# A change to a kernel

A Trainium2 kernel in raw Bass. Each change is traced through the code before it is run; then its result is given, and at the end why.

## The inputs

From the reference program:

~~~python
D_MODEL = 1024
BATCH = 1
SEQ = 256
DEPTH = 1
CHUNK = 64
GLA_HEADS = 4
GLA_DK = 64
GLA_DV = 128
GLA_GATE_RANK = 16
GLA_TAU = 16.0
ATT_HEADS = 8
ATT_DH = 64
IDX_HEADS = 8
IDX_DH = 32
TOPK_MAX = 256
Q_BLOCK = CHUNK
REL_BUCKETS = 32
REL_MAX_DIST = 128
N_GROUPS = 4
EXPERTS_PER_GROUP = 8
N_EXPERTS = N_GROUPS * EXPERTS_PER_GROUP
EXPERT_TOPK = 2
D_EXPERT = 128
EPS = 1e-6
GLA_QK_W = GLA_HEADS * GLA_DK
GLA_V_W = GLA_HEADS * GLA_DV
ATT_W = ATT_HEADS * ATT_DH
IDX_Q_W = IDX_HEADS * IDX_DH
SPLITS = (GLA_QK_W, GLA_QK_W, GLA_V_W, GLA_V_W, GLA_GATE_RANK, ATT_W, ATT_W, ATT_W, IDX_Q_W, IDX_DH, IDX_HEADS, D_MODEL, D_MODEL)
D_IN = 2 * GLA_QK_W + 2 * GLA_V_W + GLA_GATE_RANK + 3 * ATT_W + IDX_Q_W + IDX_DH + IDX_HEADS + 2 * D_MODEL
DEPTH_2 = 2
N_A_LAYERS = DEPTH_2 // 2
N_B_LAYERS = DEPTH_2 - N_A_LAYERS
D_FF = 2816
D_RNN = 1344
N_LRU_BLOCKS = 16
LRU_BLOCK = D_RNN // N_LRU_BLOCKS
CONV_WIDTH = 4
LRU_C = 8.0
N_HEADS = 16
HEAD_DIM = 64
Q_BLOCK_2 = 128
def setup_inputs(seed=0):
    out = dict(first_inputs(seed))
    for name, value in second_inputs(seed + 1).items():
        if name != "x":
            out[name + "_2"] = value
    return out
def setup_inputs(seed=0):
    import zlib
    import numpy as np
    out = dict(_drawn_inputs(seed))
    spreads = {}
    factors = {'g_gla': 4.161,
     'g_q': 8.0,
     'g_k': 8.0,
     'b_re': 8.0,
     'rg_b_a_2': 21.656,
     'rg_b_x_2': 8.0,
     'rel_bias': 3.267,
     'b_rg': 6.391,
     'ffn1_post_g_2': 2.727,
     'ffn2_post_g_2': 3.395,
     'kv_norm_g_2': 2.914}
    for name, (base, spread) in spreads.items():
        noise = np.random.default_rng([zlib.crc32(name.encode()), seed]).standard_normal(out[name].shape)
        drawn = base * np.exp(spread * noise) if base else spread * noise
        out[name] = jnp.asarray(drawn.astype(out[name].dtype))
    for name, factor in factors.items():
        out[name] = (out[name] * factor).astype(out[name].dtype)
    return out
~~~

## The kernel

This version passes the check below. Parts that the changes do not touch are left out, as marked.

~~~python
from contextlib import ExitStack
import numpy as np
import concourse.bass as bass
from concourse import mybir
F32 = mybir.dt.float32
F32R = mybir.dt.float32r
I32 = mybir.dt.int32
ALU = mybir.AluOpType
ACT = mybir.ActivationFunctionType
AX_X = mybir.AxisListType.X
P = 128
D = 1024
T = 256
NT = T // P
KT = D // P
CH = 64
EPS = 1e-6
RING = 6
# ... lines 19 to 25 left out
DENSE, VISITS = 2, 5
# ... lines 27 to 50 left out
        lo, hi = CONST[name]
# ... lines 52 to 85 left out
class Plan:
# ... lines 87 to 95 left out
    def step(self, i):
# ... lines 97 to 99 left out
PLAN = Plan()
# ... lines 101 to 109 left out
PLAN.phase("ffn0", ffn_flags(FT))
# ... lines 111 to 121 left out
HID0 = {"ffn0": H_MOE, "ffn1": H_MOE + FT, "ffn2": H_MOE + 2 * FT, "ffn3": H_MOE + 3 * FT}
# ... lines 123 to 125 left out
def two_blocks(nc, A, consts, out):
    with ExitStack() as ctx:
# ... lines 128 to 135 left out
        ps = ctx.enter_context(nc.psum_tensor("ps", [P, 8, 512], F32))
# ... lines 137 to 171 left out
        norm_tr = sem("norm_tr")
# ... lines 173 to 176 left out
        norm_hi = sem("norm_hi")
# ... lines 178 to 339 left out
        XT = {n: (xT_hi, xT_lo) for n in range(9)}
# ... lines 341 to 358 left out
        SPREAD = {"ffn0": 2, "ffn1": 4, "ffn3": 8}
        LEAD = {"ffn0": 3, "ffn1": 3, "ffn2": 1, "ffn3": 3}
# ... lines 361 to 369 left out
        ffn_w = {
            "ffn0": (A["ffn1_w_gate_2"][0], A["ffn1_w_up_2"][0], A["ffn1_w_down_2"][0]),
# ... lines 372 to 389 left out
        def _(sp):
# ... lines 391 to 409 left out
            def feed_forward(ph, n):
# ... lines 411 to 416 left out
                def step(f, last=False):
# ... lines 418 to 430 left out
                else:
                    step(0)
                    step(1)
# ... lines 434 to 479 left out
            feed_forward("ffn0", FT)
# ... lines 481 to 566 left out
        @block.tensor
        def _(pe):
            def mm3(o, a_hi, a_lo, b_hi, b_lo, start, stop):
                pe.matmul(o, a_hi, b_hi, start=start, stop=False)
                pe.matmul(o, a_hi, b_lo, start=False, stop=False)
                return pe.matmul(o, a_lo, b_hi, start=False, stop=stop)
            zeros = con[:, CONST["adm"][0] + P:CONST["adm"][0] + 2 * P]
            def keep_warm(n, bank, add_zeros=False, cols=T):
                for _ in range(n):
                    pe.matmul(ps[:, bank, 0:cols], zeros if add_zeros else ident, con[:, 0:cols], start=not add_zeros,
                              stop=not add_zeros)
            WARM = {1: (2, 2, 8), 2: (0, 0, 0), 3: (2, 2, 0), 4: (2, 3, 2), 5: (2, 3, 2), 8: (2, 3, 2)}
            def norm_group(n, t, g):
                if n == 0:
                    pe.wait_ge((x_in, sig("x1_in"))[t], 16)
                elif n < 3:
                    pe.wait_ge(x_part, X_PART[n] + t)
                    pe.wait_ge(x_ready, X_AT[n] - 1 + t)
                elif g == 0 and n != 6:
                    pe.wait_ge(x_part, X_PART[n] + t)
                else:
                    pe.wait_ge(x_ready, X_AT[n] - 1 + t)
# ... lines 589 to 595 stand in the diff
                for g in range(2):
                    norm_group(n, t, g)
            def norm(n):
                for t in range(NT):
                    norm_tile(n, t)
                if n in WARM:
                    keep_warm(WARM[n][2], 3)
            def spread(n, bank):
                pe.wait_ge(norm_diag, 2 * RB_AT[n])
                for t in range(NT):
                    m = pe.matmul(ps[:, bank, t * P:(t + 1) * P], C("ones"), diag[:, t, :], start=True, stop=True)
                m.then_inc(sig("rb_ps"), 1)
            def token_major(i, bank, k0, kn, cw, first, last, kslot=None, xT=(xT_hi, xT_lo)):
                s = i % RING
                pe.wait_ge(lo_done, i + 1)
                hi, lo = slot_view(w_hi, s, kn, cw), slot_view(w_lo, s, kn, cw)
                for k in range(kn):
                    ks = (k0 + k) if kslot is None else kslot + k
                    for t in range(NT):
                        c = slice(t * P, (t + 1) * P)
                        m = mm3(bank(t), xT[0][:, ks, c], xT[1][:, ks, c], hi[:, k, :], lo[:, k, :],
                                first and k == 0, last and k == kn - 1)
                m.then_inc(used, PLAN.step(i))
            def chunk(i, bank, cw, xT=(xT_hi, xT_lo)):
                for k0, kn in k_groups(cw):
                    token_major(i, bank, k0, kn, cw, k0 == 0, k0 + kn == KT, xT=xT)
                    i += 1
                return i
            def channel_major(s, o, step, xT=(xT_hi, xT_lo)):
                hi, lo = slot_view(w_hi, s, KT, P), slot_view(w_lo, s, KT, P)
                for k in range(KT):
                    m = mm3(o, hi[:, k, :], lo[:, k, :], xT[0][:, k, :], xT[1][:, k, :], k == 0, k == KT - 1)
                m.then_inc(used, step)
            def channel_major_wide(s, bank, step, both):
                hi, lo = slot_view(w_hi, s, KT, P), slot_view(w_lo, s, KT, P)
                o = ps[:, bank, :].rearrange("p (a t) -> p a t", a=2)
                for k in range(KT - 1):
                    pe.matmul(o, hi[:, k, :], both[:, :, k, :], start=k == 0, stop=False)
                for k in range(KT):
                    pe.matmul(ps[:, bank, 0:T], lo[:, k, :], both[:, 0, k, :], start=False, stop=False)
                m = pe.matmul(o, hi[:, KT - 1, :], both[:, :, KT - 1, :], start=False, stop=True)
                m.then_inc(used, step)
            def first_pair(n, i, outs, steps, fill=None):
                views = [(slot_view(w_hi, (i + z) % RING, KT, P), slot_view(w_lo, (i + z) % RING, KT, P)) for z in range(2)]
                x_hi, x_lo = XT[n]
                if fill:
                    fill(0)
                norm_tile(n, 0)
                if fill:
                    fill(1)
                else:
                    keep_warm(WARM[n][1], 7)
                if not fill:
                    for z in range(2):
                        pe.wait_ge(lo_done, i + z + 1)
                for g in range(2):
                    norm_group(n, 1, g)
                if fill:
# ... lines 654 to 668 stand in the diff
                        for k in range(KT):
                            pe.matmul(outs[z], lo[:, k, :], x_hi[:, k, :], start=False, stop=False)
                pe.wait_ge(xT_ready, 4 * (n + 1))
                for z, (hi, lo) in enumerate(views):
                    for k in range(KT):
                        m = pe.matmul(outs[z], hi[:, k, :], x_lo[:, k, :], start=False, stop=k == KT - 1)
                    m.then_inc(used, steps[z])
            def feed_forward(ph, n, between, after_second=None, both=xT_both, norm_n=None):
                b = PLAN.start[ph]
                c0 = HID0[ph]
                def up(f, i, par, between=None):
                    s = (b + 3 * par) % RING
                    pe.wait_ge(lo_done, i + 1)
                    channel_major_wide(s, 4 + par, 1, both)
                    if between:
                        between()
                    pe.wait_ge(lo_done, i + 2)
                    channel_major_wide((s + 1) % RING, 6 + par, 1, both)
                def up_narrow(i, par, step):
                    s = (b + 3 * par) % RING
                    xT = (both[:, 0], both[:, 1])
                    pe.wait_ge(lo_done, i + 1)
                    channel_major(s, ps[:, 4 + par, 0:T], 1, xT)
                    pe.wait_ge(lo_done, i + 2)
                    channel_major((s + 1) % RING, ps[:, 6 + par, 0:T], step, xT)
                def down_part(s, par, t, h, first, last):
                    c = slice(t * P, (t + 1) * P)
                    r = slice(h * WID, (h + 1) * WID)
                    return mm3(ps[:, 2 * t + h, :], hid_hi[:, par, c], hid_lo[:, par, c],
                               w_hi[:, s, r], w_lo[:, s, r], first, last)
                def down(hc, i, par, first, last, s=None):
                    if s is None:
                        s = (b + 3 * (1 - par) + 2) % RING
                    pe.wait_ge(hid_ready, hc)
                    pe.wait_ge(lo_done, i + 1)
                    for t in range(NT):
                        for h in range(2):
                            m = down_part(s, par, t, h, first, last)
                    m.then_inc(used, 1)
                if LEAD[ph] == 3:
                    def one_up(i, bank):
                        pe.wait_ge(lo_done, i + 1)
                        channel_major_wide(i % RING, bank, 1, both)
                    first_pair(norm_n, b, (ps[:, 0, 0:T], ps[:, 1, 0:T]), (1, PLAN.step(b + 1)))
                    between()
                    one_up(b + 3, 5)
                    one_up(b + 4, 7)
                    one_up(b + 5, 4)
                    one_up(b + 6, 6)
                    down(c0 + 1, b + 7, 0, True, False, s=(b + 7) % RING)
                    down(c0 + 2, b + 8, 1, False, False, s=(b + 8) % RING)
                    one_up(b + 9, 5)
                    one_up(b + 10, 7)
                    down(c0 + 3, b + 11, 0, False, False, s=(b + 11) % RING)
                else:
                    up_narrow(b, 0, PLAN.step(b + 1))
                    up(1, b + 3, 1, between)
                    after_second()
                    down(c0 + 1, b + 5, 0, True, False)
                with pe.Fori(4 if LEAD[ph] > 1 else 2, n - 2, 2) as f:
                    for par in range(2):
                        up(None, f * 3 + (b + 3 * par), par)
                        down(f + (c0 + par), f * 3 + (b + 3 * par + 2), 1 - par, False, False)
                f = n - 2
                up(None, f * 3 + b, 0)
                down(f + c0, f * 3 + b + 2, 1, False, False)
                up_narrow(f * 3 + b + 3, 1, 1)
                s0, s1 = (b + 3 * n - 1) % RING, (b + 3 * n) % RING
                pe.wait_ge(hid_ready, c0 + n - 1)
                pe.wait_ge(lo_done, b + 3 * n)
                for h in range(2):
# ... lines 740 to 754 left out
                    token_major(i, lambda t: ps[:, 2 * (c % 2) + t, :], k0, 2, WID, k0 == 0, k0 == 6)
            def index_scores(t):
                keys = (t + 1) * P
                for g in range(4):
                    r = slice(32 * g, 32 * g + 32)
                    for u in range(2):
                        m = pe.matmul(ps[:, 4 + g, u * T:u * T + keys], qiT[r, u, t * P:(t + 1) * P], kiT[r, 0:keys],
                                      start=True, stop=True)
                m.then_inc(sig("idx_ps"), 1)
            def qk_transposes(z, bank):
                for a4 in range(4):
                    for t in range(NT):
                        c0 = (C_QB, C_KB)[z] + a4 * P
                        m = pe.transpose(ps[:, bank + a4 // 2, (a4 % 2) * 256 + t * P:(a4 % 2) * 256 + (t + 1) * P],
                                         proj[:, t, c0:c0 + P], ident)
                m.then_inc(sig("tr2"), 1)
            norm_tile(0, 0)
            norm_tile(0, 1)
            keep_warm(1, 0, cols=P)
            def opening(t, i, x, w, stop=False):
                k0, kn = A_KS[i]
                v = slot_view(w, i, kn, A_W)
                for k in range(kn):
# ... lines 778 to 784 stand in the diff
            pe.wait_ge(xT_ready, 2)
            for i in (0, 1):
                opening(0, i, xT_lo, w_hi)
# ... lines 788 to 794 stand in the diff
            pe.wait_ge(hi_done, 3)
            for t in range(NT):
                opening(t, 2, xT_hi, w_hi)
            opening(0, 2, xT_lo, w_hi)
            pe.wait_ge(xT_ready, 4)
            for i in (0, 1):
                opening(1, i, xT_lo, w_hi).then_inc(used, 1)
            opening(1, 2, xT_lo, w_hi)
            pe.wait_ge(lo_done, 3)
            opening(0, 2, xT_hi, w_lo, True)
            opening(1, 2, xT_hi, w_lo, True).then_inc(used, 1)
            in_pieces(3, 4)
            pe.wait_ge(evicted, 1)
            pe.wait_ge(sig("ki4_ok"), 1)
            for t in range(NT):
                pe.transpose(ps[0:16, 4, t * P:(t + 1) * P], proj[:, t, C_AL:C_AL + 16], ident)
            for a2 in range(2):
                for t in range(NT):
                    pe.transpose(ps[:, 6, (2 * a2 + t) * P:(2 * a2 + t + 1) * P],
                                 proj[:, t, C_QI + a2 * P:C_QI + (a2 + 1) * P], ident)
            for t in range(NT):
                m = pe.transpose(ps[:, 7, t * P:(t + 1) * P], ki4[:, t, :], ident)
# ... lines 817 to 926 left out
            def branch(j, blocks=(0, 1)):
# ... lines 928 to 930 left out
                bank = ((2, 0), (6, 4))[z][h]
                x_hi, x_lo = ((og_hi, og_lo), (xT_hi, xT_lo))[z]
# ... lines 933 to 935 left out
                for k in blocks:
                    for t in range(NT):
                        c = (slice(None), 4 * z + k0 + k, slice(t * P, (t + 1) * P))
                        m = mm3(ps[:, bank + t, :], x_hi[c], x_lo[c], hi[:, k, :], lo[:, k, :], k0 + k == 0, k0 + k == 3)
                if 1 in blocks:
                    m.then_inc(used, PLAN.step(i))
# ... lines 942 to 1001 left out
                out_half(k, 0)
            for k in (5, 6, 7):
                out_part(k, 1, 0)
            for g in range(2):
                norm_group(1, 0, g)
            for k in (5, 6, 7):
                out_part(k, 1, 1)
            def routed(k, xT, w, start, stop):
                return pe.matmul(ps[0:36, 2, 0:T], w[:, k, :], xT[:, k, :], start=start, stop=stop)
            def moe_begin():
                b = PLAN.start["moe"]
                views = [(slot_view(w_hi, (b + z) % RING, KT, P), slot_view(w_lo, (b + z) % RING, KT, P)) for z in range(2)]
                keep_warm(WARM[1][1], 7)
                for g in range(2):
                    norm_group(1, 1, g)
                keep_warm(WARM[1][2], 3)
                pe.wait_ge(sig("wr_ok"), 1)
                for z in range(2):
                    pe.wait_ge(lo_done, b + z + 1)
                def rounded(g):
                    for z, (hi, lo) in enumerate(views):
                        for k in range(4 * g, 4 * g + 4):
# ... lines 1024 to 1031 stand in the diff
                        rounded(0)
                pe.wait_ge(xT_ready, 8)
                for k in range(KT):
                    m = routed(k, xT_lo, wr_hi, False, k == KT - 1)
                m.then_inc(sig("router_ps"), 1)
                rounded(1)
                logit_transposes()
                for z, (hi, lo) in enumerate(views):
                    for k in range(KT):
                        m = pe.matmul(ps[:, z, 0:T], hi[:, k, :], xT_lo[:, k, :], start=False, stop=k == KT - 1)
                    m.then_inc(used, (1, PLAN.step(b + 1))[z])
                def one_up(i, bank):
                    pe.wait_ge(lo_done, i + 1)
                    channel_major(i % RING, ps[:, bank, 0:T], 1)
                one_up(b + 3, 5)
                count_products()
                spread(1, 2)
                one_up(b + 4, 7)
                pe.wait_ge(*nth("place_ok", 1))
                sorted_x(0, 4)
                combine_transposes()
                rank_products()
                pe.wait_ge(hid_mul, 2)
# ... lines 1055 to 1060 left out
                dense_down(0, PLAN.start["moe"] + 5, range(NT)).then_inc(used, PLAN.step(b + 5))
# ... lines 1062 to 1084 left out
            def dense_down(e, i, tokens):
# ... lines 1086 to 1088 left out
                x_hi, x_lo = ((hid_hi[:, 0, :], hid_lo[:, 0, :]), (late_hi[:], late_lo[:]))[e]
                for t in tokens:
                    c = slice(t * P, (t + 1) * P)
                    for h in range(2):
                        r = slice(h * WID, (h + 1) * WID)
                        m = mm3(ps[:, 2 * t + h, :], x_hi[:, c], x_lo[:, c], w_hi[:, s, r], w_lo[:, s, r], e == 0, False)
                return m
            def sorted_x(first, last):
                for k in range(first, last):
                    bank = (4, 6, 5, 7)[k // 2]
                    for t in range(NT):
                        v = x_res[:, t, :].rearrange("p (c k) -> p k c", k=KT)
                        m = pe.matmul(ps[:, bank, (k % 2) * T:(k % 2 + 1) * T], v[:, k, :], place[:, t, :],
# ... lines 1102 to 1104 left out
            def pass_up(i):
# ... lines 1106 to 1111 left out
                x_hi, x_lo = {0: (xs_hi[:, 0], xs_lo[:, 0]), VISITS - 1: (xs_hi[:, 1], xs_lo[:, 1])}.get(
                    v, (xv_hi[:, v % 2], xv_lo[:, v % 2]))
                pe.wait_ge(lo_done, at + 2)
                for k in range(KT):
# ... lines 1116 to 1118 left out
                    m = mm3(ps[:, 4 + par, 0:T].rearrange("p (z c) -> p z c", z=2), x_hi[:, k, :], x_lo[:, k, :],
                            w_hi[:, s:s + 2, c], w_lo[:, s:s + 2, c], k == 0, k == KT - 1)
                m.then_inc(used, 1 + PLAN.step(at + 1))
# ... lines 1122 to 1185 left out
            feed_forward("ffn0", FT, lambda: spread(2, 3), norm_n=2)
# ... lines 1187 to 1243 left out
                g = RG - 1
                pe.wait_ge(sig("rgm_ok"), g + 1)
                for j in range(RN):
                    for h in range(2):
                        m = rg_part(g, j, 0, h)
                        if j == RN - 1:
                            m.then_inc((y_half, y0_done)[h], 1)
                for h in range(2):
                    for j in range(RN):
                        m = rg_part(g, j, 1, h)
                        if h:
                            m.then_inc(used, 1)
                        elif j == RN - 1:
                            m.then_inc(y_half, 1)
            def rg_in(first, last):
                for q in range(first, last + 1):
                    c, k0, kn = RG_PIECES[q]
                    cw = RG_CHUNKS[c][1]
                    if c >= 2 and k0 == 0:
                        pe.wait_ge(evicted, EV_RG + c - 1)
                    token_major(PLAN.start["rgin"] + q, lambda t: ps[:, 2 * (c % 2) + t, 0:cw], k0, kn, cw,
                                k0 == 0, k0 + kn == KT)
# ... lines 1266 to 1273 stand in the diff
                            pe.matmul(ps[:, t, :], xT_hi[:, 2 * q + k, t * P:(t + 1) * P], w[:, k, :],
                                      start=q == 0 and k == 0 and w is views[q][0], stop=False)
            norm_tile(3, 0)
            keep_warm(WARM[3][1], 7)
            rounded(0, 0)
            for g in range(2):
                norm_group(3, 1, g)
            rounded(1, 0)
            rounded(0, 1)
            rounded(1, 1)
            for t in range(NT):
                pe.wait_ge(xT_ready, 4 * 3 + 2 * t + 2)
                for q in range(4):
                    for k in range(2):
                        m = pe.matmul(ps[:, t, :], xT_lo[:, 2 * q + k, t * P:(t + 1) * P], views[q][0][:, k, :],
                                      start=False, stop=q == 3 and k == 1)
                    if t:
                        m.then_inc(used, 1)
            rg_in(4, 4)
            rec_transposes(0)
            rg_in(5, 8)
            rg_gates(0)
# ... lines 1296 to 1461 left out
            for k in (5, 6, 7):
                o_half(k, 0)
            o_half(5, 1)
            for h in range(2):
                for k in (6, 7):
                    o_part(k, 1, h)
            feed_forward("ffn3", FT, lambda: spread(8, 3), norm_n=8)
        @block.scalar
        def _(act):
            ch = [0]
            def link(ins):
                ch[0] += 1
                ins.then_inc(act_chain, 1)
                act.wait_ge(act_chain, ch[0])
            def hi(i, cols=PIECE, parts=P):
                if i >= len(PLAN.real) or not PLAN.real[i]:
                    return
                act.wait_ge(raw_in[i % RING], 16 * PLAN.real[i])
                if i >= RING:
                    act.wait_ge(used, i - RING + 1)
                act.activation(w_hi[0:parts, i % RING, 0:cols], raw[0:parts, i % RING, 0:cols], ACT.Copy)\
                    .then_inc(hi_done, PLAN.step(i))
# ... lines 1484 to 1494 stand in the diff
                act.wait_ge(*(((x_in, sig("x1_in"))[t], 16) if n == 0 else (x_ready, X_AT[n] - 1 + t)))
                act.activation(sq[:, t, :], x_res[:, t, :], ACT.Square, accum_out=s_(S_SSQ + t)).then_inc(norm_ssq, 1)
                act.wait_ge(norm_ssq, R_AT[n] - 1 + t)
                act.activation(s_(S_SQRT + t), s_(S_SSQ + t), ACT.Sqrt, bias=C("eps"), scale=1.0 / D)\
                    .then_inc(norm_sqrt, 1)
            def norm(n, ahead=None):
                if n == 0:
                    act.wait_ge(sig("gain0_in"), 16)
                    act.wait_ge(sig("ident_in"), 16)
                    gained(n, (0, 1))
                    hi(0, 3 * A_W)
                    hi(1, 3 * A_W)
                    gained(n, (2, 3))
                    hi(2, 2 * A_W)
                    hi(3)
                    statistics(n, 0)
                    statistics(n, 1)
                    return
                if n == 1:
                    act.wait_ge(sig("gains_in"), 128)
                if n == 1:
                    statistics(n, 0)
# ... lines 1517 to 1529 left out
            def spread(n, bank):
                act.wait_ge(sig("rb_ps"), RB_AT[n])
                act.activation(rb[:], ps[:, bank, 0:T], ACT.Copy).then_inc(norm_rb, 1)
            def sqrt_table():
                act.activation(s_(S_WARM), C("eps"), ACT.Sqrt)
# ... lines 1535 to 1541 left out
            def feed_forward(ph, n):
# ... lines 1543 to 1565 left out
                with act.Fori(4 if LEAD[ph] > 1 else 2, n - 2, 2) as f:
                    i0 = act.snap(f * 3 + b)
                    h8 = act.snap(f * 8)
                    for par in range(2):
                        for j in range(3):
                            off = 3 * par + 3 + j
                            s = (b + off) % RING
                            fill = 16 * PLAN.real[b + 6 + off]
                            hi_at(s, h8 + (fill - 16), i0 + (off - RING + 1))
# ... lines 1575 to 1584 left out
            def y_squares(j, w, half):
                sqrt_table()
# ... lines 1587 to 1678 left out
            sqrt_table()
# ... lines 1680 to 1720 left out
            def pt_copy(h, src_sg, dst, nbuf, sg, pv_sg, bank, at=0):
# ... lines 1722 to 1724 left out
                act.activation(dst[:, h % nbuf, :], ps[:, bank, 0:384], ACT.Copy).then_inc(sig(sg), 1)
# ... lines 1726 to 1753 left out
            sqrt_table()
# ... lines 1755 to 1775 left out
            def xs_rounded(g):
                act.wait_ge(*nth("xs_ps", g + 1))
                for k in range(4 * g, 4 * g + 4):
                    bank = (4, 6, 5, 7)[k // 2]
                    m = act.activation(xs_hi[:, :, k, :], ps[:, bank, (k % 2) * T:(k % 2 + 1) * T]
# ... lines 1781 to 1794 left out
                act.activation(hid_hi[:, i % 2, 0:P], ps[:, 4 + i % 2, T:T + P], ACT.Copy).then_inc(hid_hi_ok, 1)
            def visit_rounded(v, i):
                for h in range(2):
                    if h and i < NV - 1:
                        act.wait_ge(used, pass_down(i) + 1)
                    else:
                        act.wait_ge(sig("yv_ps"), v + h + 1)
                    act.activation(yv_hi[:, h * WID:(h + 1) * WID], ps[:, 6 + h, :], ACT.Copy).then_inc(sig("yv_hi_ok"), 1)
            def visit_copy(v, z):
                if v == 3 and z == 0:
                    act.wait_ge(used, V + 3 * (15 - DENSE) + 2)
                src, dst = ((xs_hi, xv_hi), (xs_lo, xv_lo))[z]
                if z:
                    act.wait_ge(sig("xs_ok"), 2)
                act.activation(dst[:, v % 2].rearrange("p k c -> p (k c)"),
                               src[:, bass.ds(tiles[v], 1)].rearrange("p t k c -> p (t k c)").bitcast(F32), ACT.Copy)\
                    .then_inc(sig("xv_ok"), 1)
            tiles = {}
            for i, (v, j) in enumerate(PASSES):
                if i > 1 and opens(i - 1):
                    visit_rounded(v - 1, i - 2)
                if i:
                    hidden_rounded(i - 1)
                if i < NV - 1:
                    hi(V + 3 * i + 5)
                act.wait_ge(used, V + 3 * i + 2)
                if i == 0:
                    act.wait_ge(*nth("cw_ok", 1))
                act.wait_ge(hid_mul, DENSE + i - 1)
                act.activation(sil[:, i % 2, 0:P], ps[:, 4 + i % 2, 0:P], ACT.Silu, scale=rv[:, v:v + 1]).then_inc(silu_done, 1)
                for q in (V + 3 * i + 6, V + 3 * i + 7):
                    if i < NV - 1:
                        hi(q)
                if i == 0:
                    act.wait_ge(*nth("ctl_ok", 1))
                    for u in (1, 2, 3):
                        tiles[u] = act.value_load(ctl[0:1, 2 + u:3 + u], min_val=0, max_val=1)
                if v < 3 and j in ((5, 6) if v == 0 else (2, 3)):
                    visit_copy(v + 1, j - (5 if v == 0 else 2))
            hidden_rounded(NV - 1)
            visit_rounded(VISITS - 1, NV - 1)
            hi(PLAN.start["ffn0"])
            hi(PLAN.start["ffn0"] + 1)
            sqrt_table()
            norm(2, PLAN.start["ffn0"] + 3)
            feed_forward("ffn0", FT)
            y_squares(0, PLAN.start["rgin"], 2)
            norm(3, PLAN.start["rgin"] + 3)
            def rg_his(first, last):
                for q in range(first, last + 1):
                    if q < len(RG_PIECES):
                        c, _, kn = RG_PIECES[q]
                        hi(PLAN.start["rgin"] + q, kn * RG_CHUNKS[c][1])
                    else:
                        hi(PLAN.start["rgin"] + q, PIECE, RB)
            def rg_evict(c):
                act.wait_ge(used, PLAN.start["rgin"] + sum(len(k_groups(RG_CHUNKS[q][1])) for q in range(c + 1)))
                if c == 0:
                    act.wait_ge(norm_rstd, R_AT[3])
                c0, cw = RG_CHUNKS[c]
                for t in range(NT):
                    m = act.activation(gx[:, t, c0:c0 + cw], ps[:, 2 * (c % 2) + t, 0:cw],
                                       ACT.Copy if c < 3 else ACT.Gelu_apprx_tanh, scale=s_(S_RSTD + t))
                m.then_inc(evicted, 1)
            def rg_sigmoids(g):
                for z, dst, bb, ready, done in ((0, gr, S_BA, "r_ps", "r_done"), (1, gi[g % 2], S_BX, "i_ps", "i_done")):
                    act.wait_ge(sig(ready), g + 1)
                    if z and g >= 2:
                        act.wait_ge(sig("scan_ok"), RN * (g - 1))
# ... lines 1864 to 2001 left out
        def _(dve):
# ... lines 2003 to 2007 left out
            def lo(i, cols=PIECE, parts=P):
                if i >= len(PLAN.real) or not PLAN.real[i]:
                    return
                dve.wait_ge(hi_done, i + 1)
                s = i % RING
                dve.tensor_tensor(w_lo[0:parts, s, 0:cols], raw[0:parts, s, 0:cols], w_hi[0:parts, s, 0:cols].bitcast(F32),
                                  ALU.subtract).then_inc(lo_done, PLAN.step(i))
# ... lines 2015 to 2018 left out
            def head_rsqrt(dst, src, n, scale, count, beside):
                m, root, y = s_(S_TMP, n), s_(S_TMP + 32, n), s_(S_TMP + 64, n)
                link(dve.tensor_scalar(m, src, scale, EPS, ALU.mult, ALU.add))
                beside()
                dve.wait_ge(sig("head_root"), count)
                link(dve.reciprocal(y, root))
                link(dve.tensor_tensor(root, y, y, ALU.mult))
                link(dve.scalar_tensor_tensor(root, root, -0.5, m, ALU.mult, ALU.mult))
                link(dve.scalar_tensor_tensor(dst, root, 1.5, y, ALU.add, ALU.mult))
            def row_rsqrt(dst, ssq, root, ssq_sem, root_sem, out_sem, count, post=1.0):
                m, y, t1 = s_(S_TMP), s_(S_TMP + 32), s_(S_TMP + 64)
                dve.wait_ge(ssq_sem, count)
                link(dve.tensor_scalar(m, ssq, 1.0 / D, EPS, ALU.mult, ALU.add))
                dve.wait_ge(root_sem, count)
                link(dve.reciprocal(y, root))
                link(dve.tensor_tensor(t1, y, y, ALU.mult))
                link(dve.scalar_tensor_tensor(t1, t1, -0.5 * post, m, ALU.mult, ALU.mult))
                dve.scalar_tensor_tensor(dst, t1, 1.5 * post, y, ALU.add, ALU.mult).then_inc(out_sem, 1)
                dve.wait_ge(out_sem, count)
            def norm(n, ahead=(), first=()):
                if n == 1:
                    dve.wait_ge(sig("gains_in"), 128)
                for i in first:
# ... lines 2042 to 2048 stand in the diff
                                                     gcol[:, n, 4 * g + k:4 * g + k + 1], XT[n][0][o].bitcast(F32),
                                                     ALU.mult, ALU.subtract)
                    m.then_inc(xT_ready, 1)
                    if n == 0 and g:
                        lo(2 * t, (3, 2)[t] * A_W)
                        lo(2 * t + 1, (3 * A_W, PIECE)[t])
                for i in ahead:
                    lo(i)
                if n != 6:
                    for t in range(NT):
                        row_rsqrt(s_(S_RSTD + t), s_(S_SSQ + t), s_(S_SQRT + t), norm_ssq, norm_sqrt, norm_rstd,
                                  R_AT[n] - 1 + t)
                        if n in RB_AT:
                            dve.tensor_scalar(diag[:, t, :], ident, s_(S_RSTD + t), None, ALU.mult).then_inc(norm_diag, 1)
            def scale_gate(w_used, par, bank, both=None):
                if both is None:
                    dve.wait_ge(used, w_used)
                    dve.tensor_tensor(sil[:, par, :], ps[:, bank, 0:T], rb[:], ALU.mult).then_inc(gate_scaled, 1)
                    return
                dve.wait_ge(used, w_used)
                dve.tensor_reduce(sil[:, par, :], ps[:, bank, :].rearrange("p (a t) -> p t a", a=2), AX_X, ALU.add)\
                    .then_inc(gate_sum, 1)
                dve.wait_ge(gate_sum, both)
                dve.tensor_tensor(sil[:, par, :], sil[:, par, :], rb[:], ALU.mult).then_inc(gate_scaled, 1)
            def unweighted(f, w_used, bank):
                dve.wait_ge(silu_done, f + 1)
                dve.wait_ge(used, w_used)
                dve.tensor_tensor(hid[:, f, :], sil[:, f, :], ps[:, bank, 0:T], ALU.mult).then_inc(hid_mul, 1)
# ... lines 2077 to 2084 left out
            def hidden(w_silu, w_used, par, scl, cnt, bank, beside=None, both=None, free=None):
                dve.wait_ge(silu_done, w_silu)
                dve.tensor_tensor(sil[:, par, :], sil[:, par, :], rb[:], ALU.mult).then_inc(hid_scl, 1)
                if beside:
                    beside()
                dve.wait_ge(hid_scl, scl)
                if both is None:
                    dve.wait_ge(used, w_used)
                    dve.tensor_tensor(hid[:, par, :], sil[:, par, :], ps[:, bank, 0:T], ALU.mult).then_inc(hid_mul, 1)
                else:
                    dve.wait_ge(used, w_used)
                    dve.tensor_reduce(hid[:, par, :], ps[:, bank, :].rearrange("p (a t) -> p t a", a=2), AX_X, ALU.add)\
                        .then_inc(up_sum, 1)
                    dve.wait_ge(up_sum, both)
# ... lines 2099 to 2106 left out
            def feed_forward(ph, n, norm_n):
# ... lines 2108 to 2110 left out
                def step(f, pieces, beside=None):
# ... lines 2112 to 2121 left out
                    hidden(c, b + 3 * f + 2, f % 2, s0 + f + 1, c, banks[1], beside, wide)
                if LEAD[ph] == 3:
# ... lines 2124 to 2131 left out
                    hidden(c0 + 2, b + 5, 1, s0 + 2, c0 + 2, 7, both=w0 + 1)
# ... lines 2133 to 2136 left out
                    hidden(c0 + 3, b + 7, 0, s0 + 3, c0 + 3, 6, both=w0 + 2, free=b + 8)
# ... lines 2138 to 2140 left out
                    hidden(c0 + 4, b + 11, 1, s0 + 4, c0 + 4, 7, both=w0 + 3, free=b + 9)
                    lo(b + 13)
                    lo(b + 14)
                else:
                    step(0, [b + 3, b + 4, b + 5])
                    step(1, [b + 6, b + 7, b + 8])
# ... lines 2147 to 2157 left out
                step(n - 2, [b + 3 * n - 3, b + 3 * n - 2, b + 3 * n - 1])
                step(n - 1, [b + 3 * n], lambda: lo(b + 3 * n + 1))
# ... lines 2160 to 2237 left out
            def choose(t, beside):
# ... lines 2239 to 2241 left out
                for r in range(8):
                    link(dve.max(top, sc))
                    link(dve.match_replace(sc, top, sc, TAKEN))
                    if r in beside:
                        beside[r]()
# ... lines 2247 to 2513 left out
            def xs_remainder(g):
                dve.wait_ge(*nth("xs_hi_ok", g + 1))
                for k in range(4 * g, 4 * g + 4):
                    bank = (4, 6, 5, 7)[k // 2]
                    m = dve.scalar_tensor_tensor(xs_lo[:, :, k, :], ps[:, bank, (k % 2) * T:(k % 2 + 1) * T]
# ... lines 2519 to 2558 left out
                    dve.tensor_tensor(yv_lo[:, r], ps[:, 6 + h, :], yv_hi[:, r].bitcast(F32), ALU.subtract)\
                        .then_inc(sig("yv_ok"), 1)
            for i, (v, j) in enumerate(PASSES):
                if i > 1 and opens(i - 1):
                    visit_remainder(v - 1)
                if i:
                    hidden_remainder(i - 1)
                if i < NV - 1:
                    lo(V + 3 * i + 5)
                if i == 0:
                    dve.wait_ge(*nth("cw_ok", 1))
                dve.wait_ge(silu_done, DENSE + i + 1)
                if i > 1:
                    dve.wait_ge(sig("hidT_ps"), i - 1)
                else:
                    dve.wait_ge(hid_ready, i + 1)
                dve.scalar_tensor_tensor(hid[:, i % 2, 0:P], ps[:, 4 + i % 2, P:2 * P], cw[:, v, j:j + 1],
                                         sil[:, i % 2, 0:P], ALU.mult, ALU.mult).then_inc(hid_mul, 1)
                for q in (V + 3 * i + 6, V + 3 * i + 7):
                    if i < NV - 1:
                        lo(q)
                if j == 4:
                    dve.wait_ge(*nth("rank_row_ok", 1))
                    dve.tensor_scalar(back[:, v % 2, :], rank_row, slot_of[:, v:v + 1], None, ALU.is_equal)\
                        .then_inc(sig("back_ok"), 1)
            hidden_remainder(NV - 1)
            visit_remainder(VISITS - 1)
            lo(PLAN.start["ffn0"])
            lo(PLAN.start["ffn0"] + 1)
            residual(PLAN.start["ffn0"], y0_done, 2)
            norm(2, ahead=(PLAN.start["ffn0"] + 3,))
            def softplus():
                y, s1, s2, acc = (s_(S_SP, RT, RB), s_(S_TMP, RT, RB), s_(S_TMP + 32, RT, RB), s_(S_TMP + 64, RT, RB))
                dve.wait_ge(sig("lam_exp"), 1)
                link(dve.tensor_scalar(s2, y, 2.0, None, ALU.add))
                link(dve.reciprocal(s2, s2))
                link(dve.tensor_tensor(s1, y, s2, ALU.mult))
                link(dve.tensor_tensor(s2, s1, s1, ALU.mult))
                link(dve.tensor_scalar(acc, s2, 2.0 / 17, 2.0 / 15, ALU.mult, ALU.add))
                for k in range(13, 0, -2):
                    link(dve.tensor_tensor(acc, acc, s2, ALU.mult))
                    link(dve.tensor_scalar(acc, acc, 2.0 / k, None, ALU.add))
                link(dve.tensor_tensor(acc, acc, s1, ALU.mult))
                link(dve.tensor_scalar(s1, s_(S_LAM, RT, RB), -1.0, 0.0, ALU.mult, ALU.max))
                link(dve.tensor_tensor(acc, acc, s1, ALU.add))
                dve.tensor_scalar(y, acc, -8.0, None, ALU.mult).then_inc(sig("sp_ok"), 1)
            feed_forward("ffn0", FT, 2)
            post_norm(0, True)
            norm(3, first=(PLAN.start["rgin"] + 2, PLAN.start["rgin"] + 3))
            def rg_los(first, last):
                for q in range(first, last + 1):
                    if q < len(RG_PIECES):
                        c, _, kn = RG_PIECES[q]
                        lo(PLAN.start["rgin"] + q, kn * RG_CHUNKS[c][1])
# ... lines 2613 to 2816 left out
~~~

## The check

Each version is built for the chip and then run in the instruction-level simulator with its race detector on. The run must end, and the outputs must be finite and agree with the reference within bounds. A version can fail by a data race, a semaphore race, a deadlock, NaN or inf, wrong values, a read of memory that it has not written, or a refusal by the build. The simulator fills memory that was never written with NaN and refuses most reads of bytes that still belong to an earlier tile.

## Change 1, to the kernel above

~~~diff
--- before.py
+++ after.py
@@ -589,7 +589,8 @@
                 v = x_res[:, t, :].rearrange("p (c k) -> p k c", k=KT)
                 for k in range(4):
                     m = pe.transpose(ps[:, 4 + 2 * t + g, k * P:(k + 1) * P], v[:, 4 * g + k, :], ident)
-                m.then_inc(norm_tr, 1)
+                    if k % 2:
+                        m.then_inc(norm_tr, 1)
             def norm_tile(n, t):
                 if n in WARM:
                     keep_warm(WARM[n][t], 7)
@@ -654,15 +655,15 @@
                     fill(2)
                 else:
                     keep_warm(WARM[n][2], 3)
-                for g in range(2):
-                    pe.wait_ge(norm_hi, 4 * n + 3 + g)
+                for k in range(KT):
+                    if k % 2 == 0:
+                        pe.wait_ge(norm_hi, 8 * n + 4 + k // 2 + 1)
                     for z, (hi, lo) in enumerate(views):
-                        if fill:
+                        if fill and k == 0:
                             pe.wait_ge(hi_done, i + z + 1)
-                        for k in range(4 * g, 4 * g + 4):
-                            pe.matmul(outs[z], hi[:, k, :], x_hi[:, k, :], start=k == 0, stop=False)
-                            if not fill:
-                                pe.matmul(outs[z], lo[:, k, :], x_hi[:, k, :], start=False, stop=False)
+                        pe.matmul(outs[z], hi[:, k, :], x_hi[:, k, :], start=k == 0, stop=False)
+                        if not fill:
+                            pe.matmul(outs[z], lo[:, k, :], x_hi[:, k, :], start=False, stop=False)
                 if fill:
                     for z, (hi, lo) in enumerate(views):
                         pe.wait_ge(lo_done, i + z + 1)
@@ -778,7 +779,7 @@
                     m = pe.matmul(ps[:, t, 0:A_W], x[:, k0 + k, t * P:(t + 1) * P], v[:, k, :],
                                   start=x is xT_hi and w is w_hi and k0 + k == 0, stop=stop and k0 + k == KT - 1)
                 return m
-            pe.wait_ge(norm_hi, 2)
+            pe.wait_ge(norm_hi, 4)
             for i in (0, 1):
                 pe.wait_ge(hi_done, i + 1)
                 opening(0, i, xT_hi, w_hi)
@@ -788,7 +789,7 @@
             for i in (0, 1):
                 pe.wait_ge(lo_done, i + 1)
                 opening(0, i, xT_hi, w_lo)
-            pe.wait_ge(norm_hi, 4)
+            pe.wait_ge(norm_hi, 8)
             for i in (0, 1):
                 opening(1, i, xT_hi, w_hi)
                 opening(1, i, xT_hi, w_lo)
@@ -1024,8 +1025,9 @@
                             pe.matmul(ps[:, z, 0:T], hi[:, k, :], xT_hi[:, k, :], start=k == 0, stop=False)
                             pe.matmul(ps[:, z, 0:T], lo[:, k, :], xT_hi[:, k, :], start=False, stop=False)
                 for g in range(2):
-                    pe.wait_ge(norm_hi, 4 + 3 + g)
                     for k in range(4 * g, 4 * g + 4):
+                        if k % 2 == 0:
+                            pe.wait_ge(norm_hi, 8 + 4 + k // 2 + 1)
                         routed(k, xT_hi, wr_hi, k == 0, False)
                         routed(k, xT_hi, wr_lo, False, False)
                     if g == 0:
@@ -1266,8 +1268,8 @@
             views = [(slot_view(w_hi, (PLAN.start["rgin"] + q) % RING, 2, WID),
                       slot_view(w_lo, (PLAN.start["rgin"] + q) % RING, 2, WID)) for q in range(4)]
             def rounded(t, g):
-                pe.wait_ge(norm_hi, 4 * 3 + 2 * t + g + 1)
                 for q in (2 * g, 2 * g + 1):
+                    pe.wait_ge(norm_hi, 8 * 3 + 4 * t + q + 1)
                     pe.wait_ge(lo_done, PLAN.start["rgin"] + q + 1)
                     for k in range(2):
                         for w in views[q]:
@@ -1484,11 +1486,13 @@
             def gained(n, groups=range(4)):
                 for j in groups:
                     t, g = j // 2, j % 2
-                    act.wait_ge(norm_tr, 4 * n + j + 1)
                     for k in range(4):
+                        if k % 2 == 0:
+                            act.wait_ge(norm_tr, 8 * n + 2 * j + k // 2 + 1)
                         m = act.activation(XT[n][0][:, 4 * g + k, t * P:(t + 1) * P], ps[:, 4 + j, k * P:(k + 1) * P], ACT.Copy,
                                            scale=gcol[:, n, 4 * g + k:4 * g + k + 1])
-                    m.then_inc(norm_hi, 1)
+                        if k % 2:
+                            m.then_inc(norm_hi, 1)
             def statistics(n, t):
                 if n in (1, 2):
                     act.wait_ge(x_part, X_PART[n] + t)
@@ -2042,7 +2046,7 @@
                     lo(i)
                 for j in range(4):
                     t, g = j // 2, j % 2
-                    dve.wait_ge(norm_hi, 4 * n + j + 1)
+                    dve.wait_ge(norm_hi, 8 * n + 2 * j + 2)
                     for k in range(4):
                         o = (slice(None), 4 * g + k, slice(t * P, (t + 1) * P))
                         m = dve.scalar_tensor_tensor(XT[n][1][o], ps[:, 4 + j, k * P:(k + 1) * P],
~~~

### Trace

1. The diff, hunk by hunk.
 - PE `norm_group`: `norm_tr` now rises after k=1 and k=3 of the four transposes into bank `4 + 2 * t + g`, twice per group.
 - PE `first_pair`: k becomes the outer loop, with waits `8 * n + 4 + k // 2 + 1` on `norm_hi`; `hi_done` waits only at k == 0; outputs are `outs[0]`, `outs[1]`.
 - PE opening: `norm_hi` 2 becomes 4, and 4 becomes 8.
 - PE `moe_begin`: router waits move inside k, `8 + 4 + k // 2 + 1`, with output in bank 2.
 - PE rgin `rounded`: the wait moves inside q, `8 * 3 + 4 * t + q + 1`.
 - ACT `gained`: waits `norm_tr` at k=0 and k=2, increments `norm_hi` at k=1 and k=3; reads bank `4 + j`.
 - DVE `norm`: waits `8 * n + 2 * j + 2`, reads bank `4 + j`.

2. Do the producer counts fit? Per norm there are four groups j = 2t+g with two increments each, so 8 per norm. For n=0, j=0, PE brings `norm_tr` to 1 after k=1 and to 2 after k=3. For j=3 the values are 7 and 8. ACT waits `8 * n + 2 * j + k // 2 + 1`: j=0 gives 1 and 2, j=3 gives 7 and 8. For n=2, j=1 it gives 19 and 20, and PE's values there are 16+3 and 16+4. The last norm, n=8, ends at 72 on both sides. The counts agree, provided every norm goes through `norm_group` and `gained`, as the n-based formulas assume; uses in left-out lines cannot be checked.

3. Do the consumers of `norm_hi` fit? In `first_pair`, n=2: k=0 waits 21, which is 8·2+2·2+1, the first half of j=2, covering columns k=0,1 of tile 1. k=2 waits 22, k=4 waits 23 (j=3, first half), k=6 waits 24. Tile 0's rounding ended at 20, earlier on ACT's strict FIFO queue. The matmul at k reads `x_hi[:, k, :]`, both tiles, and is covered.

4. Does the reordered accumulation still start correctly? For ffn0 the outputs are `ps[:, 0, 0:T]` and `ps[:, 1, 0:T]`, separate banks. `start=k == 0` is issued once per bank, before its other products. Alternating banks does not clear the other group's bits, because the zero region is one bank by the Trainium skill's PSUM page. With `fill`, `hi_done` is waited at k=0 for z=0 and for z=1, each before that slot is read. This holds.

5. The opening: 4 means j=0 and j=1 complete (tile 0), and 8 means tile 1 complete. The first reader `opening(0, i, xT_hi, w_hi)` touches tile 0 only. The thresholds double exactly.

6. The router: k=0 waits 13, k=2 waits 14, k=4 waits 15, k=6 waits 16; for n=1, j=2 and j=3 give 13 to 16. `rounded(0)` runs after g=0 and reads k=0..3, needing 14, already passed at k=2. `rounded(1)` comes after g=1 and needs 16, passed at k=6. Good.

7. rgin: t=0, q=0 waits 25 and reads k=0,1; q=1 waits 26 and reads k=2,3; q=3 waits 28 and reads k=6,7. t=1, q=3 waits 32. ACT's value for n=3, j=3, k=3 is 24+6+2 = 32. No gap.

8. DVE: j=0, n=0 waits 2, j=3 waits 8. Its read of bank `4 + j` starts only after ACT's fourth activation on that bank. ACT then works in bank `5 + j`. ACT and DVE therefore stay in separate banks, and the `XT[n][0]` values that DVE subtracts are complete.

9. What about PE against ACT within a group? Take n=0, t=0, g=0. PE queues four transposes:
 `ps[:, 4, 0:128]`, `ps[:, 4, 128:256]` (norm_tr = 1), `ps[:, 4, 256:384]`, `ps[:, 4, 384:512]` (norm_tr = 2).
 ACT passes `act.wait_ge(norm_tr, 8 * n + 2 * j + k // 2 + 1)` at 1 and reads `ps[:, 4, 0:128]`, then `ps[:, 4, 128:256]`. The byte ranges are disjoint: 0 to 1023 read, 1024 to 2047 written. The bank is the same 2 KiB bank, on all 128 partitions, so all four quadrants.

10. Is there anything that holds PE's k=2 transpose until ACT has read, or ACT until PE is done? Between k=1 and k=2 PE has no wait; the loop body is only the transpose and the increment. ACT's only wait on `norm_tr` before k=0 is value 1; its wait for 2 sits after both reads have been issued. Neither access is ordered with the other. The removed form incremented once after k=3, so ACT's first read of the bank followed PE's last write to it.

11. Could another ACT wait close it by accident? For n=0, ACT waits `gain0_in` and `ident_in` before `gained`, and these are DMA arrivals that say nothing about the third and fourth transposes. At j=1, ACT may come late after its reads of bank 4, but that is timing rather than order. For later norms the printed `gained` loop has no further wait.

12. What does the chip do? The Trainium skill's PSUM page says a TensorE write and a ScalarE read in the same bank and quadrant at once raise `PSUM_COLLISION`, whether the bytes are shared or disjoint, and that the reader mostly gets wrong data. It asks for semaphores by bank and quadrant, not by address. Step 9 is exactly that pair. It recurs for each of the four groups of every norm that uses these helpers.

13. Could a deadlock arise before that? ACT's halves depend only on PE's transposes, and PE's `norm_group` waits on x sources, not on `norm_hi` of the same group. `norm_tile(0, 0)` and `norm_tile(0, 1)` are issued before the first `norm_hi` wait. No cycle appears. The operands are the same shapes and dtypes as before, so nothing new arises for the build to refuse.

14. Weighing: all thresholds match, accumulation order is sound, and each half's data is complete when read. The one fault is the unordered access to bank 4, met at the first norm: PE writes columns 256 to 511 while ACT may read columns 0 to 255. The remaining doubt is whether the detector judges PSUM by bank or by bytes; a PSUM bank conflict counts as a data race. The forecast is a data race in bank 4 during norm 0, between the third or fourth transpose and ACT's first copies.

Verdict before the run: it fails with a data race (chance of passing: 13 in 100).

### Result

The version failed with a data race.

~~~text
PsumBankConflict: PSUM bank conflict (core 0): Activation READ(ps) and the earlier PE WRITE(ps) both use PSUM bank 4, partitions 0-31, and nothing orders them: the earlier instruction is PE instruction #4 and engine Activation is only synchronized with PE instructions through #2.
Prior Instruction I-1137 :  PE Matmult out=[dt.float32@ps_set+2432:[[4096, 128], [1, 128]]] in=[dt.float32@con_set:[[2080, 128], [1, 128]], dt.float32@x_res_set+3:[[2048, 128], [8, 128]]] start_tensor_calc=True stop_tensor_calc=True is_transpose=True tile_size=(128, 128) tile_position=(0, 0)  update:S[norm_tr]++1
Current Instruction I-7349 : ACT Activation wait:S[norm_tr]>=1 out=[dt.float32r@xT_both_set:[[4096, 128], [1, 128]]] in=[dt.float32@ps_set+2048:[[4096, 128], [1, 128]], 0, dt.float32@gcol_set:[[72, 128], [1, 1]], 0] func=ActivationFunctionType.Copy 
~~~

## Trying a fix

Steps 9 and 10 found this fault: PE instruction #4 writes bank 4, and Activation's read, released by `norm_tr` >= 1, is ordered only through #2. ACT must wait for the group's second increment before its first read. The half-group `norm_hi` increments can stay.

~~~diff
--- before.py
+++ after.py
@@ -1487,7 +1487,6 @@
                 for j in groups:
                     t, g = j // 2, j % 2
+                    act.wait_ge(norm_tr, 8 * n + 2 * j + 2)
                     for k in range(4):
-                        if k % 2 == 0:
-                            act.wait_ge(norm_tr, 8 * n + 2 * j + k // 2 + 1)
                         m = act.activation(XT[n][0][:, 4 * g + k, t * P:(t + 1) * P], ps[:, 4 + j, k * P:(k + 1) * P], ACT.Copy,
                                            scale=gcol[:, n, 4 * g + k:4 * g + k + 1])
~~~

With n=0 and j=0 the wait is 2, which PE reaches only after its fourth transpose; j=3 gives 8, and n=8 ends at 72. Every ACT read of a group's bank then follows all PE writes there, in every norm. The `norm_hi` counts and the finer consumer waits are unchanged. No new cycle arises, since PE's four transposes wait for no half of their own group. The remaining risk is a second fault in the left-out users. Chance of passing: 90 in 100.

The patched version passed the check.

The run confirms that waiting for the whole group before ACT's first read removes the conflict; the patched version was not run on a chip. It cures the fault and keeps the half-group `norm_hi` increments with their finer waits. It gives up ACT starting on half a group, so no printed wait needs the first `norm_tr` increment of a group. One increment after the k loop, awaited as `4 * n + j + 1`, would give the same order.

## Why change 1 failed

The Trainium skill's PSUM page gives the deciding rule: order two engines by bank and quadrant, whatever the addresses. Before the change, the single increment after the fourth transpose supplied that order.

A chip would be exposed too: the page measures a TensorE write beside a ScalarE read as `PSUM_COLLISION`, with mostly wrong data for the reader. Not run on a chip here.

The trace in hindsight. The forecast was right. Steps 9 and 10 decided it, and step 12 supplied the rule. The doubt in step 14, whether the detector judges PSUM "by bank or by bytes", is settled: the reported columns are disjoint.

Step 8 is false at its last group: "ACT then works in bank `5 + j`" gives bank 8 for j=3, but `ps` has banks 0 to 7. ACT has left that norm's groups by then. The closure for DVE still stands, since `8 * n + 2 * j + 2` is reached only at ACT's fourth activation on the bank.

The thresholds recounted in steps 3 and 5 to 7 are correct, and the patched version passed with them unchanged. Those of step 2 match as counts, but matching counts did not order the two engines on the bank. Step 2 states its reliance on left-out uses.

Step 13 is false where it says "ACT's halves depend only on PE's transposes": in norm 0 ACT first waits for `gain0_in` and `ident_in`, and its last two groups also stand behind `hi(0, 3 * A_W)` and `hi(1, 3 * A_W)`, which wait for `raw_in`. The change touches none of these waits, and the patched version ran to its end with them.

To carry over. When a change signals part of a group of TensorE writes early so that ScalarE or VectorE can start reading, check that each remaining write goes to another PSUM bank or quadrant or is ordered against the read; disjoint columns do not order them.
